# A change to a kernel

A Trainium2 kernel in Tile. Each change is traced through the code before it is run; then its result is given, and at the end why.

## The inputs

From the reference program:

~~~python
D_MODEL = 1024
BATCH = 1
SEQ = 512
DEPTH = 4
CHUNK = 64
N_MIXERS = 3
EPS = 1e-6
N_FOX = (DEPTH + 2) // 3
N_S5 = (DEPTH + 1) // 3
N_POOL = DEPTH // 3
FOX_HEADS = 16
FOX_HEAD_DIM = D_MODEL // FOX_HEADS
Q_BLOCK = 128
FOX_IN = 3 * D_MODEL + FOX_HEADS
FORGET_BIAS_CENTER = 3.0
S5_GROUP = 16
S5_GROUPS = D_MODEL // S5_GROUP
S5_STATE = 64
S5_DT_MIN = 1e-3
S5_DT_MAX = 1e-1
POOL_WINDOWS = (2, 4, 8, 16)
POOL_GROUPS = len(POOL_WINDOWS)
POOL_WIDTH = D_MODEL // POOL_GROUPS
D_FF = -(-8 * D_MODEL // (3 * 256)) * 256
F32 = jnp.float32
DEPTH_2 = 2
MLA_HEADS = 8
QK_NOPE_DIM = 64
QK_ROPE_DIM = 32
V_HEAD_DIM = 64
Q_LORA_RANK = 256
KV_LORA_RANK = 128
QK_HEAD_DIM = QK_NOPE_DIM + QK_ROPE_DIM
D_ATTN = MLA_HEADS * V_HEAD_DIM
ROPE_THETA = 10000.0
SSD_HEADS = 8
SSD_HEAD_DIM = 64
SSD_GROUPS = 2
SSD_STATE = 128
CONV_WIDTH = 4
CHUNK_2 = 128
D_SSD = SSD_HEADS * SSD_HEAD_DIM
D_CONV = D_SSD + 2 * SSD_GROUPS * SSD_STATE
D_MIX = D_ATTN + D_SSD
N_MOD = 6
def setup_inputs(seed=0):
    out = dict(first_inputs(seed))
    for name, value in second_inputs(seed + 1).items():
        if name != "x":
            out[name + "_2"] = value
    return out
def setup_inputs(seed=0):
    import zlib
    import numpy as np
    out = dict(_drawn_inputs(seed))
    spreads = {}
    factors = {'s5_a_re': 8.0,
     'pool_b': 8.0,
     'norm2_w_2': 2.722,
     'b_ada_2': 3.353,
     'q_a_norm_w_2': 8.0,
     'kv_a_norm_w_2': 8.0,
     'q_nope_norm_w_2': 8.0,
     'q_pe_norm_w_2': 8.0,
     'k_nope_norm_w_2': 8.0,
     'k_pe_norm_w_2': 8.0,
     'conv_b_2': 8.0,
     'd_skip_2': 3.04,
     'ssd_norm_w_2': 3.938}
    for name, (base, spread) in spreads.items():
        noise = np.random.default_rng([zlib.crc32(name.encode()), seed]).standard_normal(out[name].shape)
        drawn = base * np.exp(spread * noise) if base else spread * noise
        out[name] = __import__('jax').numpy.asarray(drawn.astype(out[name].dtype))
    for name, factor in factors.items():
        out[name] = (out[name] * factor).astype(out[name].dtype)
    return out
~~~

## The kernel

This version passes the check below. Parts that the changes do not touch are left out, as marked.

~~~python
from collections import deque
from contextlib import ExitStack
import numpy as np
import concourse.bass as bass
import concourse.tile as tile
from concourse import mybir
from concourse._compat import with_exitstack
F32 = mybir.dt.float32
F32R = mybir.dt.float32r
BF16 = mybir.dt.bfloat16
I32 = mybir.dt.int32
AF = mybir.ActivationFunctionType
ALU = mybir.AluOpType
AX = mybir.AxisListType
PSUM = bass.MemoryType.PSUM
DRAM = bass.MemoryType.DRAM
P = 128
S = 512
D = 1024
# ... lines 20 to 22 left out
NB = 4
# ... lines 24 to 26 left out
CH = 1024
# ... lines 28 to 30 left out
NJ = 64
NPAIR = 32
# ... lines 33 to 57 left out
):
    nc = tc.nc
    v, a, g_, pe, sp = nc.vector, nc.scalar, nc.gpsimd, nc.tensor, nc.sync
    cp = ctx.enter_context(tc.tile_pool(name="const", bufs=1))
# ... lines 62 to 64 left out
    ps = ctx.enter_context(tc.tile_pool(name="ps", bufs=1, space=PSUM))
    dr = ctx.enter_context(tc.tile_pool(name="dr", bufs=1, space=DRAM))
    def acc(name="acc"):
        return ps.tile([P, S], F32, name=name, tag="acc", bufs=4)
    def scp(name="sc"):
        return ps.tile([P, S], F32, name=name, tag="sc", bufs=2)
    def tpp(name="tp"):
        return ps.tile([P, S], F32, name=name, tag="tp", bufs=1)
    def pvp(name="pv"):
        return ps.tile([P, S], F32, name=name, tag="pv", bufs=1)
# ... lines 75 to 117 left out
    def wnext(n, *ks):
        s0 = st["slot"]
# ... lines 120 to 125 left out
        sl = slice(o * P, (o + n) * P)
# ... lines 127 to 131 left out
    def mm(o, l, r, s0, s1):
        pe.matmul(o, lhsT=l, rhs=r, start=s0, stop=s1)
# ... lines 134 to 142 left out
    def ts(out_, in_, s1, op0, s2=None, op1=None, eng=None):
        (eng or v).tensor_scalar(out=out_, in0=in_, scalar1=s1, scalar2=s2, op0=op0, **({"op1": op1} if op1 else {}))
    def stt(out_, in0, sc_, in1, op0, op1):
        v.scalar_tensor_tensor(out=out_, in0=in0, scalar=sc_, in1=in1, op0=op0, op1=op1)
    def tt(out_, in0, in1, op, eng=None):
        (eng or v).tensor_tensor(out=out_, in0=in0, in1=in1, op=op)
# ... lines 149 to 157 left out
        for c_ in (720, 120, 24, 6, 2, 1):
# ... lines 159 to 166 left out
        for p_ in PI2:
# ... lines 168 to 176 left out
    bg = deque()
# ... lines 178 to 181 left out
    def with_bg(th):
        out_ = []
# ... lines 184 to 196 left out
        for s_ in due[len(main)]:
# ... lines 198 to 212 left out
    def xk(k, sl=slice(None)):
        return X["h", k][:, sl], X["l", k][:, sl]
    def ntile(name, bufs=1, shape=(P, S), dtype=F32):
        return np_.tile(list(shape), dtype, name=name, tag=name, bufs=bufs)
# ... lines 217 to 229 left out
    def split_scaled(m, gcol, perm):
        src = x[:, m, :]
        h, l = new_X(m)
        hf = h.bitcast(F32)
        if perm:
            src, h, l, hf = perm_in(src), perm_out(h), perm_out(l), perm_out(hf)
        a.activation(h, src, AF.Copy, scale=gcol)
        v.scalar_tensor_tensor(out=l, in0=src, scalar=gcol, in1=hf, op0=ALU.mult, op1=ALU.subtract)
    def make_rstd(sq, perm=False, name="rstd", n=D):
        p_ = acc("nps")
        mm(p_, ones, sq, True, True)
        s_ = ntile("std")
        a.activation(s_, p_, AF.Sqrt, bias=epsc, scale=1.0 / n)
# ... lines 243 to 250 left out
    def ffn(name_gu, name_dn, lay, deferred, post):
        with tc.tile_pool(name="ffn", bufs=1, reuse_waits="tile") as fp:
            ph = fp.tile([P, KF, S], F32R, name="ph")
            pl = fp.tile([P, KF, S], F32R, name="pl")
            r = None
            for f in range(KF):
                pg, pu = acc("pg"), acc("pu")
                for t, c0 in ((pg, f * P), (pu, DFF + f * P)):
                    for k in range(KD):
                        w = wnext(1, ("t", name_gu, lay, k * P, c0))
                        p3(t, w, xk(k), k == 0, k == KD - 1)
                    if deferred and r is None:
                        r = make_rstd(nrm["sq"])
                t1 = fp.tile([P, S], F32, name="t1", tag="t1", bufs=2)
                t2 = fp.tile([P, S], F32, name="t2", tag="t2", bufs=2)
                if deferred:
                    v.tensor_tensor(out=t1, in0=pg, in1=r, op=ALU.mult)
                    a.activation(t1, t1, AF.Silu)
                    v.tensor_tensor(out=t2, in0=pu, in1=t1, op=ALU.mult)
                    g_.tensor_tensor(out=t2, in0=t2, in1=r, op=ALU.mult)
                else:
                    a.activation(t1, pg, AF.Silu)
                    v.tensor_tensor(out=t2, in0=pu, in1=t1, op=ALU.mult)
                a.activation(ph[:, f, :], t2, AF.Copy)
                v.tensor_tensor(out=pl[:, f, :], in0=t2, in1=ph[:, f, :].bitcast(F32), op=ALU.subtract)
                bgstep(3)
            for m in range(KD):
                po = acc("po")
                for f in range(KF):
                    w = wnext(1, ("t", name_dn, lay, f * P, m * P))
                    p3(po, w, (ph[:, f, :], pl[:, f, :]), f == 0, f == KF - 1)
                post(m, po)
                bgstep(3)
    def add_x(m, p_):
        v.tensor_tensor(out=x[:, m, :], in0=x[:, m, :], in1=p_, op=ALU.add)
    def attn_pair(pool, scores_of, c_of, v_of, OT, hp):
        units = [(hh, i) for i in range(NB) for hh in range(2)]
        stt = {}
        thunks = []
        def scores(u):
            hh, i = units[u]
            s_ = scp()
# ... lines 293 to 298 left out
            c_ = c_of(hh)
            if c_ is None:
                v.tensor_reduce(out=nm, in_=s_[:, :w], axis=AX.X, op=ALU.min)
                src = s_
            else:
                v.tensor_tensor_reduce(out=pr[:, :w], in0=s_[:, :w], in1=c_[:, :w], scale=1.0, scalar=3e38,
                                       op0=ALU.add, op1=ALU.min, accum_out=nm)
                src = pr
# ... lines 307 to 309 left out
        def trans(u):
# ... lines 311 to 316 left out
            pt = pool.tile([P, S], F32, name="pt", tag="pt", bufs=2)
# ... lines 318 to 324 left out
        def pv(u):
            hh, i = units[u]
            pt, rs = stt.pop(u)
            if u == 0:
                stt["o"] = pool.tile([P, NB, P], F32, name="ob", tag="ob", bufs=1)
# ... lines 330 to 343 left out
        for s_ in range(n + 2):
# ... lines 345 to 352 left out
    def out_steps(name, lay, rhs, post, open_=4, ktail=1):
        out_ = []
# ... lines 355 to 363 left out
        for m0 in range(0, KD, open_):
            for m in range(m0, m0 + open_):
                for k in range(KD - ktail):
                    out_.append(lambda m=m, k=k: step(m, range(k, k + 1)))
            for m in range(m0, m0 + open_):
                out_.append(lambda m=m: step(m, range(KD - ktail, KD)))
        return out_
    c_d = [dr.tile([16, S], F32, name=f"c_d{i}") for i in range(2)]
    def fox(lay, post):
        with tc.tile_pool(name="fox", bufs=1, reuse_waits="tile") as fp:
# ... lines 374 to 380 left out
            for k in range(KD):
                sl = slice(k * 16, k * 16 + 16)
                p3(pf[:16, :], (w[0][:, sl], w[1][:, sl]), xk(k), k == 0, k == KD - 1)
            walign(4)
            r = make_rstd(nrm["sq"])
            pc = acc("pc")
            for b in range(NB):
                mm(pc[:, b:b + 1], nrm["sq"][:, b * P:(b + 1) * P], ones[:, 0:1], True, True)
            rc = fp.tile([P, NB], F32, name="rc")
            a.activation(rc, pc[:, :NB], AF.Sqrt, bias=epsc, scale=1.0 / D)
            v.reciprocal(rc, rc)
            f, y, t, z = (
                fp.tile([P, S], F32, name=n_, tag=g0, bufs=2)[:16, :]
                for n_, g0 in (("f", "pr"), ("y", "pr"), ("t", "pt"), ("z", "pt"))
            )
            tt(f, pf[:16, :], r[:16, :], ALU.mult)
            ts(f, f, col("fox_b", lay)[:16], ALU.add)
            ts(y, f, -1.0, ALU.mult)
# ... lines 399 to 401 left out
            stt(y, f, 0.0, z, ALU.min, ALU.subtract)
            v.tensor_tensor_scan(z, ones[:16, 0:1].to_broadcast([16, S]), y, 0.0, ALU.mult, ALU.add)
            sp.dma_start(c_d[lay], z)
            for half in range(2):
                pss = [acc("pV") for _ in range(NB)]
                for k in range(KD):
                    w = wnext(4, *[("t", "fox_w_in", lay, k * P, 2 * D + half * 512 + c * P) for c in range(4)])
                    for b in range(NB):
                        p3(pss[b], xk(k, slice(b * P, (b + 1) * P)), w, k == 0, k == KD - 1)
                    bgstep()
                for b in range(NB):
                    a.activation(V[:, b, half * 512:half * 512 + 512], pss[b], AF.Copy, scale=rc[:, b:b + 1])
            HD = {}
            def proj(hp):
                out_ = []
                lo, hi = slice(0, 64), slice(64, P)
                def rt(name, n_=4):
                    return fp.tile([P, S], F32R, name=name, tag=name, bufs=n_)
                def load_c():
                    for hh in range(2):
                        t_ = fp.tile([P, S], F32, name="cbc", tag="cbc", bufs=3)
                        sp.dma_start(t_, c_d[lay][2 * hp + hh, :].partition_broadcast(P))
                        HD["c", hp, hh] = t_
                def qfin(p_):
                    t_ = fp.tile([P, S], F32, name="tq", tag="tq", bufs=1)
                    stt(t_, p_, -0.125, r, ALU.mult, ALU.mult)
                    for hh, own, oth in ((0, lo, hi), (1, hi, lo)):
                        q = rt("QA")
                        a.activation(q[own], t_[own], AF.Copy)
                        tt(q[oth], t_[own], q[own].bitcast(F32), ALU.subtract)
                        HD["q", hp, hh] = q
                def kfin(p_):
# ... lines 434 to 436 left out
                    for hh, own, oth in ((0, lo, hi), (1, hi, lo)):
                        ka = rt("KA")
                        a.activation(ka[own], t_[own], AF.Copy)
                        a.activation(ka[oth], t_[own], AF.Copy)
                        tt(kb[own], t_[own], ka[own].bitcast(F32), ALU.subtract)
                        HD["k", hp, hh] = ka
                    HD["kb", hp] = kb
                for which, fin in ((0, qfin), (1, kfin)):
                    hold = {}
                    def step(k, which=which, fin=fin, hold=hold):
                        if k == 0:
                            hold["p"] = acc("pq")
                            if which == 0:
                                load_c()
                        w = wnext(1, ("t", "fox_w_in", lay, k * P, which * D + hp * P))
# ... lines 452 to 454 left out
                    out_ += [lambda k=k, step=step: step(k) for k in range(KD)]
                return out_
            def attn(hp):
                def sc_(hh, o, ql, w):
                    w = max(w, 256)
                    own = slice(64, P) if hh else slice(0, 64)
                    q = HD["q", hp, hh]
                    mm(o[:, :w], q[:, ql], HD["k", hp, hh][:, :w], True, False)
                    mm(o[:, :w], q[own, ql], HD["kb", hp][own, :w], False, False)
# ... lines 464 to 467 left out
                main += with_bg(proj(hp))
            n_ = len(main) // KD
            lag = n_ // 4
            main += out_steps("fox_w_out", lay, lambda k: OT[k], post, ktail=2)
            mix_at(main, [(attn(hp), n_ * (hp + 1) + lag, n_ * (hp + 2) + (lag if hp < KD - 1 else 24 - n_))
                          for hp in range(KD)])
    def log1p(y, t, z):
        v.tensor_scalar(out=t, in0=y, scalar1=2.0, scalar2=None, op0=ALU.add)
        v.reciprocal(t, t)
        v.tensor_tensor(out=z, in0=y, in1=t, op=ALU.mult)
        v.tensor_tensor(out=y, in0=z, in1=z, op=ALU.mult)
        v.tensor_scalar(out=t, in0=y, scalar1=2.0 / 15, scalar2=None, op0=ALU.mult)
        for n in (13, 11, 9, 7, 5, 3):
            v.scalar_tensor_tensor(out=t, in0=t, scalar=2.0 / n, in1=y, op0=ALU.add, op1=ALU.mult)
        v.scalar_tensor_tensor(out=z, in0=t, scalar=2.0, in1=z, op0=ALU.add, op1=ALU.mult)
# ... lines 483 to 494 stand in the diff
            return bp.tile(list(shape), dtype, name="s5" + name, tag="s5" + name, bufs=bufs)
        def start():
            pr = mk("par", shape=(P, 3, NPAIR))
            sp.dma_start(pr, s5p)
            z_ = mk("z", shape=(16, P))
            g_.memset(z_, 0.0)
            for q in range(4):
                sp.dma_start(kp_d[q * 16:(q + 1) * 16, :, 0:P].rearrange("g c n -> c g n"),
                             z_.unsqueeze(1).to_broadcast([16, 16, P]))
            T["par"] = pr
            for nm in ("pr", "pi", "prn"):
                T[nm] = mk(nm, shape=(P, NPAIR, 9))
        def poles():
            pr = T["par"]
            are, aim, ldt = pr[:, 0, :], pr[:, 1, :], pr[:, 2, :]
            dt_, er, th = mk("dt"), mk("e"), mk("th")
# ... lines 511 to 520 stand in the diff
            v.memset(T["pr"][:, :, 0], 1.0)
            v.memset(T["pi"][:, :, 0], 0.0)
# ... lines 523 to 534 stand in the diff
            nr, ni = mk("nr"), T["pi"][:, :, 1]
            den, t_ = mk("den"), mk("t")
            cr, ci = mk("cr"), mk("ci")
            ts(nr, T["pr"][:, :, 1], -1.0, ALU.add)
            tt(den, are, are, ALU.mult)
            tt(t_, aim, aim, ALU.mult)
            tt(den, den, t_, ALU.add)
            v.reciprocal(den, den)
            tt(cr, nr, are, ALU.mult)
            tt(t_, ni, aim, ALU.mult)
            tt(cr, cr, t_, ALU.add)
            tt(cr, cr, den, ALU.mult)
            tt(ci, ni, are, ALU.mult)
            tt(t_, nr, aim, ALU.mult)
            tt(ci, ci, t_, ALU.subtract)
            tt(ci, ci, den, ALU.mult)
            T["cr"], T["ci"] = cr, ci
        def powers():
            r_, i_, t_ = T["pr"], T["pi"], mk("t")
            for n_ in range(2, 9):
                tt(r_[:, :, n_], r_[:, :, n_ - 1], r_[:, :, 1], ALU.mult)
                tt(t_, i_[:, :, n_ - 1], i_[:, :, 1], ALU.mult)
                tt(r_[:, :, n_], r_[:, :, n_], t_, ALU.subtract)
                tt(i_[:, :, n_], r_[:, :, n_ - 1], i_[:, :, 1], ALU.mult)
# ... lines 559 to 587 stand in the diff
            H = {}
            ps_ = slice(NB2 * q, NB2 * q + NB2)
            def load():
                H["bc"] = mk("bc", shape=(P, NB2, 4, 16), bufs=2)
                sp.dma_start(H["bc"], s5bc[:, ps_])
            def bbar():
                bc = H["bc"]
                sh = [P, NB2, 16]
                br, bi = bc[:, :, 0, :], bc[:, :, 1, :]
                cr = T["cr"][:, ps_].unsqueeze(2).to_broadcast(sh)
                ci = T["ci"][:, ps_].unsqueeze(2).to_broadcast(sh)
                o, t_ = mk("bb", shape=(P, 2, NB2, 16)), mk("t1", shape=tuple(sh))
                tt(o[:, 0], cr, br, ALU.mult)
                tt(t_, ci, bi, ALU.mult)
                tt(o[:, 0], o[:, 0], t_, ALU.subtract)
                tt(o[:, 1], cr, bi, ALU.mult)
                tt(t_, ci, br, ALU.mult)
                tt(o[:, 1], o[:, 1], t_, ALU.add)
                blk = mk("blk", shape=(P, 2, NB2, 32))
# ... lines 607 to 610 left out
            def wide(name, n_, pw, sgn, xr, xi, eng):
                sh = [P, NB2, n_, 16]
                o = [mk(name + str(i), shape=tuple(sh), bufs=1 if name == "bl" else 2) for i in range(2)]
                t_ = mk("tw" if eng is v else "twg", shape=tuple(sh))
                b4 = lambda ap: ap.unsqueeze(3).to_broadcast(sh)
                x4 = lambda ap: ap.unsqueeze(2).to_broadcast(sh)
                p_r, p_i, p_rn = (b4(T[k_][:, ps_, pw]) for k_ in ("pr", "pi", "prn"))
                tt(o[0], p_r, x4(xr), ALU.mult, eng)
                tt(t_, p_i, x4(xi), ALU.mult, eng)
                tt(o[0], o[0], t_, ALU.subtract, eng)
                tt(o[1], p_rn if sgn < 0 else p_r, x4(xi), ALU.mult, eng)
                tt(t_, p_i, x4(xr), ALU.mult, eng)
                tt(o[1], o[1], t_, ALU.subtract if sgn < 0 else ALU.add, eng)
                return o
            def bl():
                H["bl"] = wide("bl", 8, slice(7, None, -1), 1, H["bb"][:, 0], H["bb"][:, 1], v)
# ... lines 627 to 633 stand in the diff
                    for ri in range(2):
# ... lines 635 to 642 stand in the diff
                    for ri in range(2):
                        mm(p_[0:32, i * P:(i + 1) * P], H["blk"][:, ri, i, :],
                           H["cp"][ri][:, i, 0:8, :].rearrange("p t c -> p (t c)"), ri == 0, ri == 1)
                ev = mk("evk", shape=(32, NB2, P))
                a.activation(ev.rearrange("p i n -> p (i n)"), p_[0:32, :NB2 * P], AF.Copy)
                for par in range(2):
                    sp.dma_start(
                        kp_d[4 * q:4 * q + 4, :, P:2 * P].rearrange("(i two) c n -> two c i n", two=2)[par],
                        ev[par * 16:par * 16 + 16])
            return load, bbar, bl, cpow, mats, kmat
        def toep(Q):
            for s_ in range(8):
                sp.dma_start(tp_d[Q, s_ * 16:(s_ + 1) * 16],
                             kp_d[16 * Q:16 * Q + 16, :, P - 16 * s_:2 * P - 16 * s_].rearrange("g c n -> c g n"))
        blocks = [block(q) for q in range(16)]
        out_.append(blocks[0][0])
        for q in range(17):
            if q + 1 < 16:
                out_.append(blocks[q + 1][0])
            if q < 16:
                out_ += blocks[q][1:4]
            if q:
# ... lines 665 to 676 stand in the diff
            u = [ft(f"u{m}", (P, S)) for m in range(KD)]
# ... lines 678 to 695 stand in the diff
                for t in range(L5):
                    dma(t).dma_start(U[t * 16:(t + 1) * 16], u_d[gs, :, t, :].rearrange("g c j -> c g j"))
# ... lines 698 to 755 stand in the diff
                    sp.dma_start(ym, y_d[8 * m:8 * m + 8].rearrange("g c t j -> (g c) (t j)"))
                    stt(ym, u[m], col("s5_d", m), ym, ALU.mult, ALU.add)
                    a.activation(ym, ym, AF.Gelu_apprx_tanh)
                    gh, gl = new_X(m)
                    a.activation(gh, ym, AF.Copy)
                    tt(gl, ym, gh.bitcast(F32), ALU.subtract)
            r = None
            for m in range(KD):
                p_ = acc("pu5")
                for k in range(KD):
                    w = wnext(1, ("t", "s5_w_in", lay, k * P, m * P))
                    p3(p_, w, xk(k), k == 0, k == KD - 1)
                if r is None:
                    r = make_rstd(nrm["sq"], perm=True)
                tt(u[m], p_, r, ALU.mult)
                sp.dma_start(u_d[8 * m:8 * m + 8].rearrange("g c t j -> (g c) (t j)"), u[m])
                if m % 2:
                    load_U(m // 2)
                if m in (1, 3, 5):
                    load_tab(m // 2)
                if m in (3, 5, 7):
                    bmat(m // 2 - 1)
                    scan(m // 2 - 1)
                if m in (5, 7):
                    ymat(m // 2 - 2)
            gelu(0)
            load_tab(3)
            ymat(2)
            bmat(3)
            scan(3)
            gelu(1)
            first = 3
            hold = {}
            for ks in ((0, 1, 2, 3), (4, 5), (6, 7)):
                if ks[0] == 4:
                    gelu(2)
                    ymat(3)
                if ks[0] == 6:
                    gelu(3)
                for m in range(first):
                    for which in range(2):
                        if ks[0] == 0:
                            hold[m, which] = acc("pgl") if len(hold) < 4 else scp("pgl")
                        for k in ks:
                            w = wnext(1, ("t", "s5_w_glu", lay, k * P, which * D + m * P))
                            p3(hold[m, which], w, xk(k), k == 0, k == KD - 1)
            def glu(m, pv_, pg):
                sg = ft("sg", (P, S), 2)
                a.activation(sg, pg, AF.Sigmoid)
# ... lines 805 to 808 left out
            for m in range(first, KD):
                pp = [acc("pv5"), acc("pg5")]
                order = [(which, k) for which in range(2) for k in range(KD)]
                if m == KD - 1:
                    order = [(which, k) for k in range(KD) for which in range(2)]
                for which, k in order:
                    w = wnext(1, ("t", "s5_w_glu", lay, k * P, which * D + m * P))
                    p3(pp[which], w, xk(k), k == 0, k == KD - 1)
                glu(m, *pp)
# ... lines 818 to 820 left out
    def pool_mix(lay, gi, post):
        with tc.tile_pool(name="pool", bufs=1, reuse_waits="tile") as fp:
# ... lines 823 to 825 left out
            for t in range(PAD):
                g_.memset(cnt[:, t:t + 1], 1.0 / (t + 1))
            bufs_ = {}
            for e in "vg":
                for i in range(2 if e == "v" else 2):
                    for n_ in ("h", "s", "t"):
                        t_ = fp.tile([P, PAD + S], F32, name=f"pl{e}{i}{n_}")
                        g_.memset(t_[:, :PAD], 0.0)
                        bufs_[e, i, n_] = t_
            cnt_e = {"v": 0, "g": 0}
            def window(k, e):
                gi_ = k // 2
                eng = v if e == "v" else g_
                b = cnt_e[e] % 2
                cnt_e[e] += 1
                h, s_, t_ = (bufs_[e, b, n_] for n_ in "hst")
                hv = h[:, PAD:]
                stt(hv, x[:, k, :], col("mix_g", gi * KD + k), r, ALU.mult, ALU.mult)
                src, dst = h, s_
                for lv in range(gi_ + 1):
                    sh = 1 << lv
                    tt(dst[:, PAD:], src[:, PAD:], src[:, PAD - sh:PAD + S - sh], ALU.add, eng)
                    src, dst = dst, (t_ if dst is s_ else s_)
                w = 2 << gi_
                o = dst[:, PAD:]
                tt(o[:, :w - 1], src[:, PAD:PAD + w - 1], cnt[:, :w - 1], ALU.mult)
                tt(o[:, :w - 1], o[:, :w - 1], hv[:, :w - 1], ALU.subtract)
                stt(o[:, w - 1:], src[:, PAD + w - 1:], 1.0 / w, hv[:, w - 1:], ALU.mult, ALU.subtract)
                xh, xl = new_X(k)
                a.activation(xh, o, AF.Copy)
                tt(xl, o, xh.bitcast(F32), ALU.subtract)
                return dst
            def prod(gr):
                for m in range(2):
                    p_ = acc("pp")
# ... lines 861 to 864 left out
                    y = fp.tile([P, S], F32, name="py", tag="py", bufs=2)
                    ts(y, p_, col("pool_b", km), ALU.add, col("pool_s", km), ALU.mult)
# ... lines 867 to 879 left out
    mod = cp.tile([P, 96], F32, name="mod")
    acol = cp.tile([P, 32], F32, name="acol")
    def modc(lay, which, k):
        i = lay * 48 + which * 8 + k
        return mod[:, i:i + 1]
    def ada_thunks(bp):
        T = {}
        W = 512
        part = bp.tile([P, 192], F32, name="adap")
        def load(i):
            T[i] = bp.tile([P, W], F32, name="adaw", tag="adaw", bufs=2)
            sp.dma_start(T[i], wada[i // 2, :, (i % 2) * W:(i % 2) * W + W])
        def start():
            T["c"] = bp.tile([P, D], F32, name="cbc")
            sp.dma_start(T["c"], crow[0, :].partition_broadcast(P))
            load(0)
        def act():
            a.activation(T["c"], T["c"], AF.Silu)
        def step(i):
            if i + 1 < 192:
                load(i + 1)
            j = bp.tile([P, W], BF16, name="adaj", tag="adaj", bufs=1)
            v.scalar_tensor_tensor(out=j, in0=T.pop(i), scalar=1.0, in1=T["c"][:, (i % 2) * W:(i % 2) * W + W],
                                   op0=ALU.mult, op1=ALU.mult, accum_out=part[:, i:i + 1])
        def end():
            p2 = part.rearrange("p (i two) -> p two i", two=2)
# ... lines 906 to 926 left out
        p_ = acc("nps2")
        mm(p_, ones, nrm["sq2"], True, True)
        t_ = ntile("std")
        tt(t_, r, r, ALU.mult)
        tt(t_, t_, p_, ALU.mult)
        a.activation(t_, t_, AF.Sqrt, bias=epsc, scale=1.0 / D)
# ... lines 933 to 951 left out
    def rope_thunks(bp, T):
        def load():
            T["pi"] = bp.tile([P, S], I32, name="pi", tag="adaw", bufs=2)
            sp.dma_start(T["pi"], pos[0, :].partition_broadcast(P))
        def build():
            th = bp.tile([P, S], F32, name="th", tag="adaw", bufs=2)
            sn, cs = T["c"][:, 0:S], T["c"][:, S:2 * S]
# ... lines 959 to 972 left out
    def open_late():
        late["p"] = p_ = ctx.enter_context(tc.tile_pool(name="late", bufs=1, reuse_waits="tile"))
# ... lines 975 to 979 left out
        t_ = pool.tile([P, P], F32, name=name)
# ... lines 981 to 986 left out
    def hybrid(lay, G, post):
        CS, CK, BQ, BK, BP = G
        W = "w_in_2"
        with tc.tile_pool(name="hyb", bufs=1, reuse_waits="tile") as fp:
            def ft(name, shape=(P, S), dtype=F32, **kw):
                return fp.tile(list(shape), dtype, name=name, **kw)
# ... lines 993 to 1011 left out
            def rms_small(p_sq, n, r_name="rs5"):
                s_ = ft("sd5", tag="sd5", bufs=2)
# ... lines 1014 to 1027 left out
            def latent(part):
# ... lines 1029 to 1049 left out
                else:
# ... lines 1051 to 1054 left out
                    r3 = rms_small(p3_, 1)
# ... lines 1056 to 1073 left out
            def dts():
# ... lines 1075 to 1078 left out
                t_, e_, z_, w_ = sm
# ... lines 1080 to 1108 left out
            def qk_pair(hp):
                out_ = []
                def qa_(hh):
                    h = 2 * hp + hh
                    H = {}
                    def s0():
# ... lines 1115 to 1121 left out
                    def s1():
# ... lines 1123 to 1129 left out
                def k_():
                    H = {}
                    def s0():
                        H["p"] = acc("pk")
                        c0 = 2 * hp * 128
# ... lines 1135 to 1138 left out
                    def s1():
# ... lines 1140 to 1142 left out
                        for hh in range(2):
                            kt[2 * hp + hh] = ft("kt", tag="kt", bufs=4)
                            sl = slice(hh * 64, hh * 64 + 64)
# ... lines 1146 to 1151 left out
            def ssd_chunk(c):
                cs = slice(c * P, (c + 1) * P)
                H = {}
# ... lines 1155 to 1189 left out
                def yoff():
                    p_ = acc("pyo")
                    for g in range(2):
                        mm(p_[:, g * 256:g * 256 + 256], Cf[g][:, cs], St[:, g * 256:g * 256 + 256], True, True)
                    t_ = ft("yo", tag="xy", bufs=2)
                    tt(v8(t_), v8(p_), h64(acs["ea"][:, c * 8:c * 8 + 8]), ALU.mult)
                    tt(y[:, c], y[:, c], t_, ALU.add, g_)
                def states():
                    p_ = acc("pst")
                    for g in range(2):
                        mm(p_[:, g * 256:g * 256 + 256], H["bt"][:, g * P:(g + 1) * P], H["xd"][:, g * 256:g * 256 + 256], True, True)
                    if c == 0:
                        a.activation(St, p_, AF.Copy)
# ... lines 1203 to 1211 left out
                out_ = []
                if c < NB - 1:
                    out_.append(t_b)
                out_ += [lambda: lmat(0), lambda: lmat(1), lambda: smat(0), lambda: smat(1)]
                if c:
                    out_.append(yoff)
                if c < NB - 1:
                    out_.append(states)
                out_ += [ydiag, gate]
                return out_
            ssq = ft("ssq", (P, 8))
            def ssd_out(cat):
                out_ = []
# ... lines 1225 to 1227 left out
                def nrm_(c):
                    for g in range(2):
                        gs = slice(g * 256, g * 256 + 256)
                        stt(y[:, c, gs], y[:, c, gs], ssq[:, c * 2 + g:c * 2 + g + 1], ssdw[:, gs], ALU.mult, ALU.mult)
                def fin(i):
# ... lines 1233 to 1236 left out
                    a.activation(cat[4 + i][0], p_, AF.Copy)
                    tt(cat[4 + i][1], p_, cat[4 + i][0].bitcast(F32), ALU.subtract)
# ... lines 1239 to 1251 left out
            for k in range(KD):
                w = wnext(4, *[("t", W, lay, k * P, 416 + c * P) for c in range(4)])
                for b in range(NB):
                    p3(pz[b], xk(k, slice(b * P, (b + 1) * P)), w, k == 0, k == KD - 1)
# ... lines 1256 to 1258 left out
            for b in range(NB):
                p_ = acc("pvv")
                p3(p_, [t_[:, b * P:(b + 1) * P] for t_ in kvn], wv, True, True)
                a.activation(V[:, b], p_, AF.Copy)
# ... lines 1263 to 1269 left out
            for hp in range(4):
                def sc_(hh, o, ql, w, hp=hp):
                    mm(o[:, :w], qt[2 * hp + hh][:, ql], kt[2 * hp + hh][:, :w], True, False)
                def ot(hp_):
                    cat[hp_] = new_X(hp_)
                    return cat[hp_]
                at = attn_pair(fp, sc_, lambda hh: None,
                               lambda j, hh, hp=hp: V[:, j, (2 * hp + hh) * 64:(2 * hp + hh) * 64 + 64], ot, hp)
                side = ssd[hp * n_ssd // 4:(hp + 1) * n_ssd // 4]
                if hp < 3:
                    nxt, both = qk_pair(hp + 1), []
                    for i in range(max(len(side), len(nxt))):
                        both += side[i:i + 1] + nxt[i:i + 1]
                    side = both
                mix(at, side)
# ... lines 1285 to 1298 left out
        return f
    def then(upd, fin):
        def f(m, p_):
            upd(m, p_)
            if fin is not None:
                fin(m)
        return f
    fd = finish_deferred
    f0 = fd("mix_g", 0)
    for m in range(KD):
        f0(m)
    if stage():
        with tc.tile_pool(name="s5t", bufs=1, side="right", reuse_waits="tile") as bp:
            bg.extend(s5_tables(bp))
            fox(0, then(add_x, fd("ffn_g", 0)))
# ... lines 1314 to 1320 stand in the diff
        ada_pool = ExitStack()
        bg.extend(ada_thunks(ada_pool.enter_context(tc.tile_pool(name="ada", bufs=1, side="right", reuse_waits="tile"))))
    if stage():
        ffn("ffn_w_gate_up", "ffn_w_down", 1, True, then(add_x, square_x))
    if stage():
        pool_mix(0, 2, then(add_x, fd2("ffn_g", 2)))
    if stage():
        ffn("ffn_w_gate_up", "ffn_w_down", 2, True, then(add_x, fd("mix_g", 3)))
    if upto > 8:
        open_late()
    if stage():
        fox(1, then(add_x, fd("ffn_g", 3)))
    if upto > 8:
        while bg:
            bgstep()
        ada_pool.close()
    if stage():
        ffn("ffn_w_gate_up", "ffn_w_down", 3, True, then(add_x, square_both if upto > 8 else None))
# ... lines 1339 to 1341 left out
    for lay in range(2):
        if stage():
# ... lines 1344 to 1346 left out
            hybrid(lay, G, then(gated(lay, 2), square_x))
        if stage():
            ada_split(lay, 1, make_rstd(nrm["sq"]))
            ffn("w_gate_up_2", "w_down_2", lay, False, then(gated(lay, 5), square_x if lay == 0 else None))
    for k in range(KD):
        sp.dma_start(out[k * P:(k + 1) * P, :], x[:, k, :])
def _w_tile(ins, key):
    if key is None:
        return np.zeros((P, P), np.float32)
    kind, name, lay = key[:3]
    w = ins[name][lay]
    if kind == "t":
        return w[key[3]:key[3] + P, key[4]:key[4] + P]
    if kind == "f":
        return w[:, 3 * D:3 * D + 16].reshape(KD, P, 16).transpose(1, 0, 2).reshape(P, P)
    if kind == "g":
# ... lines 1363 to 1365 left out
    for at, c0, n in picks:
        t[:, at:at + n] = w[r0:r0 + P, c0:c0 + n]
    return t
def _pack_weights(ins, keys, nchunk):
    w = np.zeros((nchunk, P, SLOTS, P), np.float32)
    for i, key in enumerate(keys):
# ... lines 1372 to 1374 left out
def _fm(vec):
    return np.asarray(vec).reshape(-1, P).T
def _pack_cols(ins):
    c = np.zeros((P, NCOLS), np.float32)
    def put(name, arr):
        at, n = COLS[name]
        c[:, at:at + n] = arr
    put("mix_g", np.concatenate([_fm(t) for t in ins["mix_norm_g"]], 1))
    put("ffn_g", np.concatenate([_fm(t) for t in ins["ffn_norm_g"]], 1))
    put("fin_g", _fm(ins["final_norm_g"]))
    put("s5_d", _fm(ins["s5_d"][0]))
    put("pool_b", _fm(ins["pool_b"][0]))
    put("pool_s", _fm(ins["pool_scale"][0]))
    put("n1", np.concatenate([_fm(t) for t in ins["norm1_w_2"]], 1))
    put("n2", np.concatenate([_fm(t) for t in ins["norm2_w_2"]], 1))
    put("b_ada", np.concatenate([_fm(t) for t in ins["b_ada_2"]], 1))
    put("qa_w", np.concatenate([_fm(t) for t in ins["q_a_norm_w_2"]], 1))
    put("kva_w", np.concatenate([_fm(t) for t in ins["kv_a_norm_w_2"]], 1))
# ... lines 1393 to 1401 left out
    put("conv_w", np.concatenate([_fm(ins["conv_w_2"][l][t]) for l in range(2) for t in range(4)], 1))
    put("conv_b", np.concatenate([_fm(t) for t in ins["conv_b_2"]], 1))
# ... lines 1404 to 1411 left out
def _consts():
# ... lines 1413 to 1416 left out
    return np.concatenate([eye, tri, mq, -mq.T], 1).astype(np.float32)
def _pair(t):
    return t.reshape(NPAIR, 2, 64, -1).transpose(1, 2, 0, 3).reshape(P, NPAIR, -1)
def _pack_s5(ins):
# ... lines 1421 to 1423 left out
    bc = np.stack([_pair(t) for t in (ins["s5_b_re"][0], ins["s5_b_im"][0], *ct)], 2)
    return np.ascontiguousarray(p), np.ascontiguousarray(bc)
def _arrays(ins, keys, nchunk):
    s5p, s5bc = _pack_s5(ins)
    return {
        "xT": np.ascontiguousarray(ins["x"][0].T),
# ... lines 1430 to 1443 left out
def _build(nchunk=NCHUNK, upto=99):
# ... lines 1445 to 1447 left out
    for name, shape in _SHAPES.items():
        if name == "wst":
            shape = (nchunk, P, CH)
        dt_ = mybir.dt.int32 if name == "pos" else F32
        aps.append(nc.dram_tensor(f"in_{name}_dram", shape, dt_, kind="ExternalInput").ap())
    aps.append(nc.dram_tensor("out_0_dram", (D, S), F32, kind="ExternalOutput").ap())
# ... lines 1454 to 1464 left out
~~~

## The check

Each version is built for the chip and then run in the instruction-level simulator with its race detector on. The run must end, and the outputs must be finite and agree with the reference within bounds. A version can fail by a data race, a semaphore race, a deadlock, NaN or inf, wrong values, a read of memory that it has not written, or a refusal by the build. The simulator fills memory that was never written with NaN and refuses most reads of bytes that still belong to an earlier tile. Tile gives a tile its slot at its first write; tiles of one tag take their slots in the order in which the code first writes them, while other ready work may be reordered; a deadlock over slots is found when the kernel is built. The race detector takes semaphore waits and drains, with what follows from them, as order. Queue order serves between TensorE's matmuls and transposes, except in the row-tile case below; on another engine it does not order a compute instruction's write after an earlier compute instruction's read, whatever the distance. It also counts as data races, when nothing orders them, two engines on one PSUM bank and 32-partition quadrant, reads included; two matmuls from different row tiles of one tiling mode into one bank and quadrant; and two Pool instructions in which different Q7 cores both read or both write the same 16 partitions, the cores being counted from each operand's start partition. A wait on an engine's compute instruction covers its earlier compute instructions. Most reads of SBUF or PSUM bytes last written under another tensor's name are refused, padding included.

## Change 1, to the kernel above

~~~diff
--- before.py
+++ after.py
@@ -483,12 +483,13 @@
     NQ = 4
     u_d = dr.tile([64, 16, L5, NJ], F32, name="u_d")
     y_d = dr.tile([64, 16, L5, NJ], F32, name="y_d")
-    bm_d = dr.tile([16, P, 2, 2, P], F32, name="bm_d")
-    cm_d = dr.tile([16, P, 2, 2, P], F32, name="cm_d")
+    bm_d = dr.tile([16, P, 4 * P], F32, name="bm_d")
+    cm_d = dr.tile([NQ, P, 16, P], F32, name="cm_d")
     kp_d = dr.tile([64, 16, 2 * P], F32, name="kp_d")
     tp_d = dr.tile([NQ, P, 16, P], F32, name="tp_d")
-    rot_d = dr.tile([8, P, 2, 4, NJ], F32, name="rot_d")
-    rho = cp.tile([P, NPAIR], F32, name="rho")
+    rot_d = dr.tile([NQ, 2, P, 16, NJ], F32, name="rot_d")
+    rho_d = dr.tile([P, NPAIR, 2], F32, name="rho_d")
+    turn0 = cp.tile([P, 2, NPAIR], F32, name="turn0")
     def s5_tables(bp):
         T = {}
         def mk(name, dtype=F32, shape=(P, NPAIR), bufs=1):
@@ -511,10 +512,14 @@
             exp_exact(dt_, ldt, mk)
             tt(er, are, dt_, ALU.mult)
             tt(th, aim, dt_, ALU.mult)
+            rho = mk("rho")
             ts(rho, er, 8.0, ALU.mult)
             exp_exact(rho, rho, mk)
+            for ri in range(2):
+                for par in range(2):
+                    sp.dma_start(rho_d[ri * 64:ri * 64 + 64, :, par], rho[par * 64:par * 64 + 64])
             exp_exact(er, er, mk)
-            sn, cs = mk("sin"), mk("cos")
+            cs, sn = turn0[:, 0, :], turn0[:, 1, :]
             sincos(sn, cs, th, mk)
             tt(T["pr"][:, :, 1], er, cs, ALU.mult)
             tt(T["pi"][:, :, 1], er, sn, ALU.mult)
@@ -523,12 +528,6 @@
             t_ = mk("t")
             for _ in range(3):
                 csquare(cs, sn, t_)
-            T["cs"], T["sn"] = cs, sn
-        def csquare(c_, s_, t_):
-            tt(t_, s_, s_, ALU.mult)
-            stt(s_, s_, 2.0, c_, ALU.mult, ALU.mult)
-            tt(c_, c_, c_, ALU.mult)
-            tt(c_, c_, t_, ALU.subtract)
         def coef():
             pr = T["par"]
             are, aim = pr[:, 0, :], pr[:, 1, :]
@@ -559,29 +558,6 @@
                 tt(t_, i_[:, :, n_ - 1], r_[:, :, 1], ALU.mult)
                 tt(i_[:, :, n_], i_[:, :, n_], t_, ALU.add)
             ts(T["prn"], r_, -1.0, ALU.mult)
-        def turns(q):
-            sl = slice(4 * q, 4 * q + 4)
-            o = mk("rot", shape=(P, 2, 4, NJ))
-            t_ = mk("tw", shape=(P, 4, NJ // 2))
-            pc, psn, pt = mk("pc", shape=(P, 4)), mk("ps", shape=(P, 4)), mk("pt", shape=(P, 4))
-            v.memset(o[:, 0, :, 0], 1.0)
-            v.memset(o[:, 1, :, 0], 0.0)
-            v.tensor_copy(pc, T["cs"][:, sl])
-            v.tensor_copy(psn, T["sn"][:, sl])
-            m = 1
-            while m < NJ:
-                c0, s0, c1, s1 = o[:, 0, :, 0:m], o[:, 1, :, 0:m], o[:, 0, :, m:2 * m], o[:, 1, :, m:2 * m]
-                bc = [t.unsqueeze(2).to_broadcast([P, 4, m]) for t in (pc, psn)]
-                tm = t_[:, :, 0:m]
-                tt(c1, c0, bc[0], ALU.mult)
-                tt(tm, s0, bc[1], ALU.mult)
-                tt(c1, c1, tm, ALU.subtract)
-                tt(s1, c0, bc[1], ALU.mult)
-                tt(tm, s0, bc[0], ALU.mult)
-                tt(s1, s1, tm, ALU.add)
-                csquare(pc, psn, pt)
-                m *= 2
-            sp.dma_start(rot_d[q], o)
         out_ = [start, poles, coef, powers]
         NB2 = 2
         def block(q):
@@ -627,7 +603,10 @@
             def cpow():
                 H["cp"] = wide("cp", 9, slice(0, 9), -1, H["bc"][:, :, 2, :], H["bc"][:, :, 3, :], g_)
                 for ri in range(2):
-                    sp.dma_start(cm_d[q, :, :, ri, :], H["cp"][ri][:, :, 1:9, :].rearrange("p i t c -> p i (t c)"))
+                    for par in range(2):
+                        g0 = 4 * (q % 4) + par
+                        sp.dma_start(cm_d[q // 4, ri * 64:ri * 64 + 64, g0:g0 + 3:2, :],
+                                     H["cp"][ri][par * 64:par * 64 + 64, :, 1:9, :].rearrange("p i t c -> p i (t c)"))
             def mats():
                 p_ = acc("s5p")
                 for i in range(NB2):
@@ -635,8 +614,11 @@
                         o0 = (i * 2 + ri) * P
                         pe.transpose(p_[:, o0:o0 + P], H["bl"][ri][:, i].rearrange("p t c -> p (t c)"), ident)
                 ev = mk("ev", shape=(P, 2 * NB2 * P))
-                a.activation(ev, p_, AF.Copy)
-                sp.dma_start(bm_d[q].rearrange("p i r n -> p (i r n)"), ev)
+                for i in range(NB2):
+                    sl = slice(i * 2 * P, (i + 1) * 2 * P)
+                    a.activation(ev[:, sl].rearrange("p (par r n) -> p r par n", par=2, r=2),
+                                 p_[:, sl].rearrange("p (r par n) -> p r par n", par=2, r=2), AF.Copy)
+                sp.dma_start(bm_d[q], ev)
             def kmat():
                 p_ = acc("s5k")
                 for i in range(NB2):
@@ -665,12 +647,52 @@
                 out_ += blocks[q - 1][4:]
             if q % 4 == 1 and q > 1:
                 out_.append(lambda Q=q // 4 - 1: toep(Q))
-            if q % 2 and q < 16:
-                out_.append(lambda q=q // 2: turns(q))
         out_.append(lambda: toep(3))
         return out_
+    def s5_turns(bp):
+        NP8 = 8
+        def turns(Q):
+            sl = slice(NP8 * Q, NP8 * Q + NP8)
+            def mk(name, shape):
+                return bp.tile(list(shape), F32, name="tr" + name, tag="tr" + name, bufs=1)
+            o = mk("o", (P, 2, NP8, NJ))
+            t_ = mk("t", (P, NP8, NJ // 2))
+            pc, psn, pt = mk("pc", (P, NP8)), mk("ps", (P, NP8)), mk("pt", (P, NP8))
+            v.memset(o[:, 0, :, 0], 1.0)
+            v.memset(o[:, 1, :, 0], 0.0)
+            v.tensor_copy(pc, turn0[:, 0, sl])
+            v.tensor_copy(psn, turn0[:, 1, sl])
+            m = 1
+            while m < NJ:
+                c0, s0, c1, s1 = o[:, 0, :, 0:m], o[:, 1, :, 0:m], o[:, 0, :, m:2 * m], o[:, 1, :, m:2 * m]
+                bc = [t.unsqueeze(2).to_broadcast([P, NP8, m]) for t in (pc, psn)]
+                tm = t_[:, :, 0:m]
+                tt(c1, c0, bc[0], ALU.mult)
+                tt(tm, s0, bc[1], ALU.mult)
+                tt(c1, c1, tm, ALU.subtract)
+                tt(s1, c0, bc[1], ALU.mult)
+                tt(tm, s0, bc[0], ALU.mult)
+                tt(s1, s1, tm, ALU.add)
+                csquare(pc, psn, pt)
+                m *= 2
+            def put(which, half, src):
+                for par in range(2):
+                    sp.dma_start(rot_d[Q, which, half * 64:half * 64 + 64, par:16:2, :], src[par * 64:par * 64 + 64])
+            put(0, 0, o[:, 0])
+            put(0, 1, o[:, 0])
+            put(1, 1, o[:, 1])
+            ng = mk("o", (P, 2, NP8, NJ))
+            ts(ng[:, 0], o[:, 1], -1.0, ALU.mult, eng=g_)
+            put(1, 0, ng[:, 0])
+        return [lambda Q=Q: turns(Q) for Q in range(NQ)]
+    def csquare(c_, s_, t_):
+        tt(t_, s_, s_, ALU.mult)
+        stt(s_, s_, 2.0, c_, ALU.mult, ALU.mult)
+        tt(c_, c_, c_, ALU.mult)
+        tt(c_, c_, t_, ALU.subtract)
     def s5(lay, post):
-        GQ, PQ = 16, 8
+        GQ = 16
+        N16 = GQ * NJ
         with tc.tile_pool(name="s5", bufs=1, reuse_waits="tile") as fp:
             def ft(name, shape, bufs=1):
                 return fp.tile(list(shape), F32, name=name, tag=name, bufs=bufs)
@@ -678,18 +700,17 @@
             H = {}
             def dma(i):
                 return sp if i % 2 else a
+            rho = ft("rho", (P, 64))
+            sp.dma_start(rho, rho_d.rearrange("p i r -> p (i r)"))
             def load_tab(Q):
-                for i, (kind, src) in enumerate((("b", bm_d), ("c", cm_d))):
-                    H[kind, Q] = ft("tb" + kind, (P, PQ, 2, P), 1 if kind == "b" else 2)
-                    for h in range(2):
-                        sp.dma_start(H[kind, Q][:, 4 * h:4 * h + 4].rearrange("p (q i) r n -> p q (i r n)", q=2),
-                                     src[4 * Q + 2 * h:4 * Q + 2 * h + 2].rearrange("q p i r n -> p q (i r n)"))
-                H["t", Q] = ft("tbt", (P, GQ, P), 2)
-                sp.dma_start(H["t", Q], tp_d[Q])
-                H["rot", Q] = ft("rot", (P, 2, PQ, NJ), 2)
-                for ri in range(2):
-                    sp.dma_start(H["rot", Q][:, ri].rearrange("p (q i) j -> p q i j", q=2),
-                                 rot_d[2 * Q:2 * Q + 2, :, ri].rearrange("q p i j -> p q i j"))
+                H["b", Q] = ft("tbb", (P, GQ, P))
+                sp.dma_start(H["b", Q].rearrange("p (q n) m -> p q (n m)", q=4),
+                             bm_d[4 * Q:4 * Q + 4].rearrange("q p n -> p q n"))
+                for kind, src in (("c", cm_d), ("t", tp_d)):
+                    H[kind, Q] = ft("tb" + kind, (P, GQ, P))
+                    sp.dma_start(H[kind, Q], src[Q])
+                H["rot", Q] = ft("rot", (P, 2, N16))
+                sp.dma_start(H["rot", Q], rot_d[Q].rearrange("w p g j -> p w (g j)"))
             def load_U(Q):
                 H["U", Q] = U = ft("U", (P, GQ, NJ), 2)
                 gs = slice(GQ * Q, GQ * Q + GQ)
@@ -698,58 +719,48 @@
             def bmat(Q):
                 U, t_ = H["U", Q], H["b", Q]
                 H["pb", Q] = pb = [scp("pb") for _ in range(2)]
-                for i in range(PQ):
-                    for par in range(2):
-                        for ri in range(2):
-                            mm(pb[ri][par * 64:par * 64 + 64, i * NJ:(i + 1) * NJ],
-                               t_[:, i, ri, par * 64:par * 64 + 64], U[:, 2 * i + par, :], True, True)
+                for gl in range(GQ):
+                    mm(pb[gl // 8][:, (gl % 8) * NJ:(gl % 8 + 1) * NJ], t_[:, gl, :], U[:, gl, :], True, True)
             def scan(Q):
-                pb = H["pb", Q]
-                rot = H["rot", Q]
-                cs, sn = (rot[:, ri].rearrange("p i j -> p (i j)") for ri in range(2))
-                d0 = ft("d0", (P, PQ, NJ))
-                v.tensor_copy(d0, rho[:, PQ * Q:PQ * Q + PQ].unsqueeze(2).to_broadcast([P, PQ, NJ]))
-                v.memset(d0[:, :, 0:1], 0.0)
-                d0 = d0.rearrange("p i j -> p (i j)")
-                w_ = ft("w", (P, 2, S))
-                t_ = ft("wt", (P, 2, S))
-                tt(w_[:, 0], pb[0], cs, ALU.mult)
-                tt(t_[:, 0], pb[1], sn, ALU.mult)
-                tt(w_[:, 1], pb[1], cs, ALU.mult)
-                tt(t_[:, 1], pb[0], sn, ALU.mult)
-                tt(w_[:, 0], w_[:, 0], t_[:, 0], ALU.add)
-                tt(w_[:, 1], w_[:, 1], t_[:, 1], ALU.subtract)
-                for ri in range(2):
-                    v.tensor_tensor_scan(w_[:, ri], d0, w_[:, ri], 0.0, ALU.mult, ALU.add)
-                Z = ft("Z", (P, 2, PQ, NJ + 1), 2)
-                g_.memset(Z[:, :, :, 0:1], 0.0)
-                zv = [Z[:, ri, :, 1:] for ri in range(2)]
-                r3 = lambda ap: ap.rearrange("p (i j) -> p i j", i=PQ)
-                t2 = ft("wt", (P, 2, S))
-                tt(zv[0], r3(w_[:, 0]), r3(cs), ALU.mult, g_)
-                tt(t2[:, 0], w_[:, 1], sn, ALU.mult)
-                tt(zv[1], r3(w_[:, 0]), r3(sn), ALU.mult, g_)
-                tt(t2[:, 1], w_[:, 1], cs, ALU.mult)
-                tt(zv[0], zv[0], r3(t2[:, 0]), ALU.subtract)
-                tt(zv[1], zv[1], r3(t2[:, 1]), ALU.add)
+                pb, rot = H["pb", Q], H["rot", Q]
+                lo, hi = slice(0, 64), slice(64, P)
+                d0 = ft("d0", (P, GQ, NJ))
+                g_.tensor_copy(d0, rho[:, GQ * Q:GQ * Q + GQ].unsqueeze(2).to_broadcast([P, GQ, NJ]))
+                g_.memset(d0[:, :, 0:1], 0.0)
+                d0 = d0.rearrange("p g j -> p (g j)")
+                w_, t_ = ft("w", (P, N16)), ft("wt", (P, N16))
+                for h in range(2):
+                    sl = slice(h * S, (h + 1) * S)
+                    tt(t_[lo, sl], pb[h][hi], rot[hi, 1, sl], ALU.mult)
+                    tt(t_[hi, sl], pb[h][lo], rot[lo, 1, sl], ALU.mult)
+                    tt(w_[:, sl], pb[h], rot[:, 0, sl], ALU.mult)
+                    tt(w_[:, sl], w_[:, sl], t_[:, sl], ALU.add)
+                    v.tensor_tensor_scan(w_[:, sl], d0[:, sl], w_[:, sl], 0.0, ALU.mult, ALU.add)
+                Z = ft("Z", (P, GQ, NJ + 1))
+                g_.memset(Z[:, :, 0:1], 0.0)
+                r3 = lambda ap: ap.rearrange("p (g j) -> p g j", j=NJ)
+                t2 = ft("wt", (P, N16))
+                for h in range(2):
+                    sl, gs = slice(h * S, (h + 1) * S), slice(h * 8, h * 8 + 8)
+                    tt(Z[:, gs, 1:], r3(w_[:, sl]), r3(rot[:, 0, sl]), ALU.mult, g_)
+                    tt(t2[lo, sl], w_[hi, sl], rot[hi, 1, sl], ALU.mult)
+                    tt(t2[hi, sl], w_[lo, sl], rot[lo, 1, sl], ALU.mult)
+                    tt(Z[:, gs, 1:], Z[:, gs, 1:], r3(t2[:, sl]), ALU.subtract)
                 H["Z", Q] = Z
             def ymat(Q):
                 pp = [tpp("py"), pvp("py")]
                 t_, c_, Z, U = H["t", Q], H["c", Q], H["Z", Q], H["U", Q]
                 for gl in range(GQ):
-                    i, par = divmod(gl, 2)
-                    hp_ = slice(par * 64, par * 64 + 64)
-                    o = pp[par][:, i * NJ:(i + 1) * NJ]
+                    o = pp[gl // 8][:, (gl % 8) * NJ:(gl % 8 + 1) * NJ]
                     mm(o, t_[:, gl, :], U[:, gl, :], True, False)
-                    for ri in range(2):
-                        mm(o, c_[hp_, i, ri, :], Z[hp_, ri, i, 0:NJ], False, ri == 1)
-                Y = ft("Y", (P, GQ, NJ), 1)
-                yv = Y.rearrange("p (i two) j -> p two i j", two=2)
-                for par in range(2):
-                    a.activation(yv[:, par], pp[par].rearrange("p (i j) -> p i j", i=PQ), AF.Copy)
+                    mm(o, c_[:, gl, :], Z[:, gl, 0:NJ], False, True)
+                Y = ft("Y", (P, N16))
+                for h in range(2):
+                    a.activation(Y[:, h * S:(h + 1) * S], pp[h], AF.Copy)
                 gs = slice(GQ * Q, GQ * Q + GQ)
+                yv = Y.rearrange("p (g j) -> p g j", j=NJ)
                 for t in range(L5):
-                    dma(t).dma_start(y_d[gs, :, t, :].rearrange("g c j -> c g j"), Y[t * 16:(t + 1) * 16])
+                    dma(t).dma_start(y_d[gs, :, t, :].rearrange("g c j -> c g j"), yv[t * 16:(t + 1) * 16])
             def gelu(Q):
                 for m in (2 * Q, 2 * Q + 1):
                     ym = ft("ym", (P, S), 2)
@@ -1314,7 +1325,9 @@
             while bg:
                 bgstep()
     if stage():
-        ffn("ffn_w_gate_up", "ffn_w_down", 0, True, then(add_x, fd("mix_g", 1, True)))
+        with tc.tile_pool(name="s5r", bufs=1, side="right", reuse_waits="tile") as bp:
+            bg.extend(s5_turns(bp))
+            ffn("ffn_w_gate_up", "ffn_w_down", 0, True, then(add_x, fd("mix_g", 1, True)))
     if stage():
         s5(0, then(add_x_perm, fd2("ffn_g", 1)))
     if upto > 8:
~~~

### Trace

1. The diff, hunk by hunk.
 - Scratch: `bm_d` is [16, P, 512], `cm_d` [4, P, 16, P], `rot_d` [4, 2, P, 16, 64]. `rho_d` [P, 32, 2] is new in DRAM, and `turn0` [P, 2, 32] in `const` replaces `rho` there.
 - `poles`: `rho` becomes a `bp` tile, four DMAs store it to `rho_d`, and `cs`/`sn` become views of `turn0`.
 - The old `csquare` and `turns(q)` leave `s5_tables`, with the calls that queued them.
 - `cpow`: four stores per block into `cm_d`. `mats`: two permuting ScalarE copies from PSUM into `ev`, then one store.
 - `s5_turns(bp)`: four thunks with tags `tro`, `trt`, `trpc`, `trps`, `trpt`, each `bufs=1`.
 - `s5`: `rho` is loaded as [P, 64]; `tbc`, `tbt`, `rot` and `Z` go to one buffer; `bmat`, `scan` and `ymat` hold real and imaginary parts on partitions 0-63 and 64-127.
 - Main: pool `s5r` is opened on the right side around ffn 0, and `bg` gets the four thunks.

2. Scratch and `poles`. `cs, sn = turn0[:, 0, :], turn0[:, 1, :]` are filled by `sincos(sn, cs, th, mk)`, whose body is left out. The three `csquare(cs, sn, t_)` calls then update them in place, after `T["pr"][:, :, 1]` and `T["pi"][:, :, 1]` have used the first values. So `turn0` ends with the angle times 8, as `T["cs"]` did. `csquare` is now defined in the outer function before `bg` is drained, so the name resolves.

3. `rho_d[ri * 64:..., :, par]` from `rho[par * 64:...]`: both sides are [64, 32]. Flattened, column 2i+par is the group number, and all 64 columns and 128 partitions are written by the four DMAs. `rho_d.rearrange("p i r -> p (i r)")` reads [P, 64] under the same tensor. No unwritten byte remains.

4. `cpow`: for q=0, par=0, `g0:g0+3:2` gives groups 0 and 2; for q=3, par=1 it is 13:16:2, groups 13 and 15. Each has two entries for `p i (t c)` with i=2. Over four blocks, two pars and two parts, all of a `cm_d` quarter is covered.

5. `mats`: the transposes leave columns (i, r, par, n) in `p_`. The copy's output view of `"p (par r n) -> p r par n"` and its input view have one shape, [P, 2, 2, 64], so `ev` holds (i, par, r, n). Loaded four blocks at a time, group gl has 128 columns (r, n), which is what `t_[:, gl, :]` as lhsT needs to put real on outputs 0-63 and imaginary on 64-127. Values agree.

6. `turns(Q)`, tile by tile. `def mk(name, shape)` returns `bp.tile(..., tag="tr" + name, bufs=1)`. Q=0: `o = mk("o", (P, 2, NP8, NJ))` takes tag `tro`, its only slot, at `v.memset(o[:, 0, :, 0], 1.0)`. The doubling loop runs m = 1, 2, 4, 8, 16, 32 and fills columns 0 to 63. `t_` is 32 columns wide, enough for m=32. The three `put` calls read `o[:, 0]` twice and `o[:, 1]` once.

7. Then `ng = mk("o", (P, 2, NP8, NJ))`: the same tag, the same single slot. Its first write is `ts(ng[:, 0], o[:, 1], -1.0, ALU.mult, eng=g_)`, which also reads `o`. Question: can `ng` get the slot before this instruction runs? The slot belongs to `o` until `o` is released, and a release depends on every accessor of `o`. This very `ts` is an accessor. So it needs a slot that is freed only after it has completed. No reordering of other work breaks that: the cycle is inside one instruction.

8. Might `reuse_waits="tile"` on `s5r` change it? The argument names how reuse waits are formed, and its code is not printed. The read of `o[:, 1]` would still have to come before the handover of its bytes, and the write to `ng[:, 0]` after it, in one instruction. An in-place write would go through `o` itself, as `exp_exact(rho, rho, mk)` does with one tile; here two tiles are named. Distinct tiles do not alias while both live. A second slot does not exist: `bufs=1`. The finding is a slot deadlock, present on the first thunk.

9. Do the thunks run at all? `bg.extend(s5_turns(bp))` precedes ffn 0, which calls `bgstep(3)` after every f and every m: KF = 2816/128 = 22, plus 8 trips, which is far more than four thunks need. The body of `bgstep` is left out, but `bg` is drained before the later stages by design, and `rot_d` is needed in `s5`. So the instruction is traced.

10. Sign use in `put`: part 1 holds -sin on 0-63 and +sin on 64-127. In `scan`, `t_[lo] = pb[h][hi] * rot[hi, 1]` is imag times sin, added to real; `t_[hi]` is real times -sin. Backward, `t2[lo]` is imag times sin and is subtracted; `t2[hi]` is -real times sin, subtracted, hence added. The arithmetic is sound.

11. Operands in `scan`: `pb[h][hi]` in PSUM and `rot[hi, 1, sl]` in SBUF start at partition 64 alike, and `w_[hi]` with `rot[hi, 1]` are two SBUF inputs of one quadrant. At most one PSUM input appears. The GpSimd instructions touch only SBUF: `d0`, `rho`, `Z`, `w_`, `rot`.

12. One buffer for `Z`, `tbc`, `tbt`, `rot`: `load_tab(1)` at m=3 is written before `ymat(0)` at m=5, so its `tbc` DMA waits for `ymat(0)`. `ymat(0)` needs `Z` of 0, `U` of 0 and table 0, none of which depend on `load_tab(1)`. `Z` of 1 likewise waits for `ymat(0)` only, and `t2 = ft("wt", ...)` follows the last read of `t_`. No cycle is seen there if ready work can pass. The narrower reading of queue order is not needed for the verdict.

13. Space: `s5r` needs 4096 + 1024 bytes plus three small tiles per partition, and `tbc` and `tbt` in `s5` shrink by 8 KiB each. Growth is small and the full total is left out.

14. Weighing. The layouts, signs and operand placements close. The one certain fault is that `ng` shares the one-slot tag `tro` with `o`, which its first write reads. It is met on every schedule, while the kernel is built, before anything runs. The forecast is a deadlock over that slot.

Verdict before the run: it deadlocks (chance of passing: 4 in 100).

### Result

The version deadlocked.

~~~text
DeadlockException: Deadlock detected!
Tile tro_4120 (needed by I-4121, InstTensorScalarPtr from kernel.py::144) is waiting for a slot of tag 'tro' (without tag= or offset=, a tile's tag is its name) of pool 's5r' (bufs=1); all of that tag's slots are held by tro_4045.
Tile trps_4206 (needed by I-4211, InstTensorCopy from kernel.py::664) is waiting for a slot of tag 'trps' (without tag= or offset=, a tile's tag is its name) of pool 's5r' (bufs=1); all of that tag's slots are held by trps_4127.
Tile trpc_4205 (needed by I-4210, InstTensorCopy from kernel.py::663) is waiting for a slot of tag 'trpc' (without tag= or offset=, a tile's tag is its name) of pool 's5r' (bufs=1); all of that tag's slots are held by trpc_4126.
Tile Z_6909 (needed by I-6910, InstMemset from kernel.py::740) is waiting for a slot of tag 'Z' (without tag= or offset=, a tile's tag is its name) of pool 's5' (bufs=1); all of that tag's slots are held by Z_6782.
Tile d0_6894 (needed by I-6895, InstTensorCopy from kernel.py::728) is waiting for a slot of tag 'd0' (without tag= or offset=, a tile's tag is its name) of pool 's5' (bufs=1); all of that tag's slots are held by d0_6767.
Tile tbc_6743 (needed by I-6744, InstDMACopy from kernel.py::711) is waiting for a slot of tag 'tbc' (without tag= or offset=, a tile's tag is its name) of pool 's5' (bufs=1); all of that tag's slots are held by tbc_6660.
Tile tbt_6745 (needed by I-6746, InstDMACopy from kernel.py::711) is waiting for a slot of tag 'tbt' (without tag= or offset=, a tile's tag is its name) of pool 's5' (bufs=1); all of that tag's slots are held by tbt_6662.
Tile tbb_6868 (needed by I-6869, InstDMACopy from kernel.py::707) is waiting for a slot of tag 'tbb' (without tag= or offset=, a tile's tag is its name) of pool 's5' (bufs=1); all of that tag's slots are held by tbb_6741.
[cut]
~~~

## Trying a fix

Step 7 found this: tro_4120 is `ng`, I-4121 is its negating `ts`, and tro_4045 is the `o` it reads. The trps and trpc waits belong to a later thunk; the s5 waits likely follow. The message is cut. Negating `o[:, 1]` in place needs no second slot.

~~~diff
--- before.py
+++ after.py
@@ -682,7 +682,6 @@
             put(0, 1, o[:, 0])
             put(1, 1, o[:, 1])
-            ng = mk("o", (P, 2, NP8, NJ))
-            ts(ng[:, 0], o[:, 1], -1.0, ALU.mult, eng=g_)
-            put(1, 0, ng[:, 0])
+            ts(o[:, 1], o[:, 1], -1.0, ALU.mult, eng=g_)
+            put(1, 0, o[:, 1])
         return [lambda Q=Q: turns(Q) for Q in range(NQ)]
     def csquare(c_, s_, t_):
~~~

Input and output of the negation are now one range of one live tile, so no slot is requested. The write waits for the stores by `put(1, 1, o[:, 1])`, and the last stores wait for it; the signs in `rot_d` stay right. No space is added. The risk is a fault hidden in `s5`: the one-slot tables and `Z` wait only for earlier readers, so no cycle shows there, though left-out bodies and the full space total stay unseen. Chance of passing: 85 in 100.

The patched version passed the check.

The run confirms that negating `o[:, 1]` in place removes the wait on `tro`, and that no cycle was hidden in `s5`; the patched version was not run on a chip. The patch cures the fault and keeps the whole change. It gives up an overlap: the negation now waits for the stores of `put(1, 1, o[:, 1])`. A negated tile under its own tag, 2048 bytes per partition, would avoid that wait.

## Why change 1 failed

The deciding rule is that a tile gets its slot at its first write, as the check's text says, while the holder of a one-slot tag is released only after all its accessors. A first write that reads the holder must therefore follow a release that must follow it. Before the change, `turns(q)` took one `rot` tile per round and stored it with one DMA. No negated copy was made, because the signs were handled in `scan`.

The waits in `s5` are downstream: `rot_d[0]` never gets its last store, so `scan(0)` cannot finish and `ymat(0)` cannot follow it.

On a chip. The build stops while the instructions are being ordered, so no program exists and nothing reaches a chip.

The trace in hindsight. The forecast was right, and steps 6 and 7 decided it: one slot, and a first write that reads the holder. Two steps hold a false statement. Step 6 says that the doubling loop fills columns 0 to 63; it writes columns 1 to 63, and the two memsets write column 0, which changes nothing in the verdict. Step 9 says "`bg` is drained before the later stages by design"; the printed `while bg:` loops follow fox 0 and precede `ada_pool.close()`, and none is printed between ffn 0 and `s5`. The 30 calls of `bgstep(3)` (22 + 8) carry that point, though its body is left out, and the message confirms that the thunks were traced. Step 8 argued that `reuse_waits="tile"` would not help, without its code; the deadlock bears that out. Step 12 left open the queue order behind the single-buffer tables; the patched version passed with those buffers unchanged, so they do not deadlock.

To carry over. When a tile must take the slot of an earlier tile of its tag, check whether its first write reads that earlier tile; a helper that derives the tag from its name argument can hide this. If the first write reads the earlier tile, give them separate tags or slots, or write in place through the first tile once its old values have been read.
